# A change to a kernel

A Trainium2 kernel in raw Bass. Each change is traced through the code before it is run; then its result is given, and at the end why.

## The inputs

From the reference program:

~~~python
D_MODEL = 1024
BATCH = 1
SEQ = 256
DEPTH = 1
CHUNK = 64
N_META = 16
Q_BLOCK = 128
N_PAD = Q_BLOCK - N_META
PREFIX = N_PAD + N_META
MIX_WIDTH = D_MODEL
RET_HEADS = 4
RET_DV = (MIX_WIDTH // 2) // RET_HEADS
RET_DK = RET_DV // 2
FOX_HEADS = 8
FOX_DH = (MIX_WIDTH // 2) // FOX_HEADS
D_FF = 2816
CONV_W = 3
ROPE_BASE = 10000.0
EPS = 1e-6
NEG = -1e30
RET_QK = RET_HEADS * RET_DK
RET_V = RET_HEADS * RET_DV
FOX_W = FOX_HEADS * FOX_DH
SPLIT_POINTS = (RET_QK, 2 * RET_QK, 2 * RET_QK + RET_V, 2 * RET_QK + 2 * RET_V,
                2 * RET_QK + 2 * RET_V + FOX_W, 2 * RET_QK + 2 * RET_V + 2 * FOX_W,
                2 * RET_QK + 2 * RET_V + 3 * FOX_W)
IN_WIDTH = 2 * RET_QK + 2 * RET_V + 3 * FOX_W + FOX_HEADS
DEPTH_2 = 2
SB_HEADS = 8
SB_HEAD_DIM = 64
SB_WIDTH = SB_HEADS * SB_HEAD_DIM
CONV_CH = D_MODEL // 2
CONV_K = 31
NORM_EPS = 1e-6
LN_EPS = 1e-5
IN_SIZES = [SB_WIDTH, SB_WIDTH, SB_WIDTH, CONV_CH, CONV_CH, D_MODEL, D_MODEL]
def setup_inputs(seed=0):
    out = dict(first_inputs(seed))
    for name, value in second_inputs(seed + 1).items():
        if name != "x":
            out[name + "_2"] = value
    return out
def setup_inputs(seed=0):
    import zlib
    import numpy as np
    out = dict(_drawn_inputs(seed))
    spreads = {}
    factors = {'ret_norm_g': 5.411,
     'ffn_norm_g': 3.419,
     'conv_b': 5.02,
     'conv_b_2': 3.576,
     'conv_ln_b_2': 6.626}
    for name, (base, spread) in spreads.items():
        noise = np.random.default_rng([zlib.crc32(name.encode()), seed]).standard_normal(out[name].shape)
        drawn = base * np.exp(spread * noise) if base else spread * noise
        out[name] = __import__('jax').numpy.asarray(drawn.astype(out[name].dtype))
    for name, factor in factors.items():
        out[name] = (out[name] * factor).astype(out[name].dtype)
    return out
~~~

## The kernel

This version passes the check below. Parts that the changes do not touch are left out, as marked.

~~~python
from collections import namedtuple
from contextlib import ExitStack
import numpy as np
import concourse.bass as bass
from concourse import mybir
F32 = mybir.dt.float32
F32R = mybir.dt.float32r
ALU = mybir.AluOpType
ACT = mybir.ActivationFunctionType
P = 128
D = 1024
DC = D // P
SEQ, META = 256, 16
T = META + SEQ
FF = 2816
FC = FF // P
LAYERS = 2
RET_H, RET_DK, RET_DV, CHUNK = 4, 64, 128, 64
FOX_H, FOX_DH = 8, 64
SB_H, SB_DH = 8, 64
CONV_W, CONV_K = 3, 31
CC = 4
T_A, T_B = META - CONV_W + 1, META
HALF_D = D // 2
G_FIRST_LAST = 3 + 3 * LAYERS
LAST_SLABS, LAST_HALF = FC, FC // 2
# ... lines 27 to 57 left out
BLK = [(0, 128), (128, 256), (256, 272)]
SB_AT = [16, 288, 0]
SBW, SB_SEG = 432, 144
FOX_A, FOX_B, FOX_W = slice(0, P), slice(P, 3 * P), 3 * P
FOX_MASK = FOX_W + T
FOX_LO = slice(32, 32 + FOX_H)
RET_FROM = [0, 80, 208]
RET_AT = [0, 272, 464]
RETW = 528
# ... lines 67 to 76 left out
PRM_G = 0
PRM_RETG = 80
PRM_WFF = PRM_RETG + RET_H
PRM_CW1 = PRM_WFF + DC * FOX_H
PRM_CB1 = PRM_CW1 + FC * CONV_W
PRM_CW2 = PRM_CB1 + FC
PRM_CB2 = PRM_CW2 + LAYERS * CC * CONV_K
PRM_LNG = PRM_CB2 + LAYERS * CC
PRM_LNB = PRM_LNG + LAYERS * CC
# ... lines 86 to 94 stand in the diff
SC1["ff"] = (SC1["decay"][0], T)
SC1["fe"] = (SC1["decay"][0] + T, T)
SC1["fm"] = (SC1["decay"][0] + 2 * T, T)
SC1_CONST = SC1["prob"][0]
# ... lines 99 to 142 left out
TAPS = tap_plan()
FORGET, TURN_V = 2, 5
FOX_AT = [6, 8, 10, 12, 14]
FOX_PAIRS, TAIL = 4, 4
# ... lines 147 to 152 stand in the diff
def build(nc, hT, meta2, w8, w11, fbias, prm_d, cst1_d, cst_d, gain_d, out_d):
    ctx = ExitStack()
    with ctx:
        def sb(name, shape, dt=F32):
            return ctx.enter_context(nc.sbuf_tensor(name, shape, dt))
        def sem(name):
            return ctx.enter_context(nc.semaphore(name))
# ... lines 160 to 169 left out
        proj = sb("proj", [P, 24, T])
        vT = sb("vT", [P, 3, 512])
# ... lines 172 to 183 left out
        rinv = sb("rinv", [P, T])
        gmix = sb("gmix", [P, 2 * DC])
        ones = cst[:, 0:P]
        ident = cst[:, P:2 * P]
        signs = proj[:, RG:RG + 4, :].rearrange("p c t -> p (c t)")[:, 0:2 * P + SBW]
        minus_later, minus_ones, hide = signs[:, 0:P], signs[:, P:2 * P], signs[:, 2 * P:]
        def s1(name):
            a, n = SC1[name]
            return scr[:, a:a + n]
# ... lines 193 to 199 stand in the diff
        prob, probT, decay_a = (s1(x).rearrange("p (b n) -> p b n", b=2) for x in ("prob", "probT", "decay"))
        prob_tail = s1("prob")[:, 0:T]
        qz = s1("qz").rearrange("p (c n) -> p c n", c=CC)
        decay_b = proj[:, RET_DECAY:RET_DECAY + 4, :].rearrange("p c t -> p (c t)")[:, 0:2 * RETW].rearrange("p (b n) -> p b n", b=2)
        decays = [decay_a, decay_b]
        vT2 = [s1("prob")[:, 0:3 * P], s1("prob")[:, 3 * P:], s1("qz")[:, 0:3 * P], s1("lf")]
# ... lines 206 to 213 stand in the diff
        keep, attn = (s2(x).rearrange("p (b n) -> p b n", b=2) for x in ("keep", "attn"))
        keep_hi, keep_lo = (ax[:, k, SPARE_KEEP:SPARE_KEEP + 4, :].rearrange("p c t -> p (c t)")[:, 0:2 * SBW]
                            .rearrange("p (b n) -> p b n", b=2) for k in range(2))
# ... lines 217 to 220 left out
        flat = proj[:, :, :].rearrange("p c t -> p (c t)")
# ... lines 222 to 227 left out
        W = [ctx.enter_context(nc.psum_tensor(f"W{i}", [P, 512], F32)) for i in range(4)]
        XP = ctx.enter_context(nc.psum_tensor("XP", [P, 2, 512], F32))
        XQ = ctx.enter_context(nc.psum_tensor("XQ", [P, 2, 512], F32))
# ... lines 231 to 236 stand in the diff
        mm_done = sem("mm_done")
        evac_done = sem("evac_done")
        xh_ready, xl_ready = sem("xh_ready"), sem("xl_ready")
        sq_ready, acc_done = sem("sq_ready"), sem("acc_done")
        acc_zero = sem("acc_zero")
        stat_mm, sqrt_ready, r_ready = (sem(x) for x in ("stat_mm", "sqrt_ready", "r_ready"))
        conv_ready, act_ready = sem("conv_ready"), sem("act_ready")
        prod_ready = sem("prod_ready")
        ah_ready, al_ready = sem("ah_ready"), sem("al_ready")
        cv_first, cv_step = sem("cv_first"), sem("cv_step")
        zero_set, warm_set, rest_zero = sem("zero_set"), sem("warm_set"), sem("rest_zero")
        half_landed = sem("half_landed")
        hi_first, lo_first = sem("hi_first"), sem("lo_first")
        h_landed = [sem(f"h_landed{i}") for i in range(DC // 2)]
# ... lines 251 to 264 stand in the diff
                             "rsqrt_ready", "rn_step", "rg_ready", "ro_ready", "ro_hi", "ro_lo"))
        gain_step, gain_ready = sem("gain_step"), sem("gain_ready")
        fin_zero, fin_sq, fin_add, fin_mm, fin_sqrt, fin_ready, fin_h = (
            sem(x) for x in ("fin_zero", "fin_sq", "fin_add", "fin_mm", "fin_sqrt", "fin_ready", "fin_h"))
        meta_sq, meta_sum, meta_h, meta_hi, meta_lo = (
            sem(x) for x in ("meta_sq", "meta_sum", "meta_h", "meta_hi", "meta_lo"))
        wo_half, minus_ready = sem("wo_half"), sem("minus_ready")
        ln_high, ln_low = sem("ln_high"), sem("ln_low")
        sum_hi, sum_lo = sem("sum_hi"), sem("sum_lo")
        glu_sig, u_ready, conv_step = (sem(x) for x in ("glu_sig", "u_ready", "conv_step"))
        v2_mm, v2_ready = sem("v2_mm"), sem("v2_ready")
        z_mm, soft_step, keep_ready, cum_mm, attn_ready, o_mm, o_hi, o_lo, hide_ready, tap_first, keep_high, keep_low = (
            sem(x) for x in ("z_mm", "soft_step", "keep_ready", "cum_mm", "attn_ready", "o_mm", "o_hi", "o_lo",
                             "hide_ready", "tap_first", "keep_high", "keep_low"))
        ln_step, ln_sum, ln_mm, ln_cent, ln_sq, ln_sqrt, ln_rcp, ln_norm, ln_silu, s_hi, s_lo = (
            sem(x) for x in ("ln_step", "ln_sum", "ln_mm", "ln_cent", "ln_sq", "ln_sqrt", "ln_rcp", "ln_norm",
                             "ln_silu", "s_hi", "s_lo"))
        sig_ready, mix_ready, mix_hi, mix_lo = (
            sem(x) for x in ("sig_ready", "mix_ready", "mix_hi", "mix_lo"))
        h_turned, h_moved = sem("h_turned"), sem("h_moved")
        tok_mm, tok_res, tok_sq, pre_ready, tok_gain, tok_root, tok_ready, out_vector, out_scalar, out_sent = (
            sem(x) for x in ("tok_mm", "tok_res", "tok_sq", "pre_ready", "tok_gain", "tok_root", "tok_ready", "out_vector",
# ... lines 287 to 289 left out
            return DC * p
        def first_square(m):
            return (X[0], X[1], W[3])[m % 3][:, 0:T]
# ... lines 293 to 299 stand in the diff
            at = (0, 0, 3 * P, T)[hd]
            return X[hd][0:T - 2 * P, at:at + 64]
        POOL_ALL, SHARED, POOL_NONE = (0, 1, 2, 3), (0, 2), ()
# ... lines 303 to 308 left out
        UP1, WO1, DOWN1 = x_places(T_A, T_B), a_places(T_A), (d_places(T_B), SHARED)
# ... lines 310 to 404 left out
        def _(pool):
            def lo(g, j, place):
                pool.wait_ge(hi_ready[j], g + 1)
                pool.tensor_tensor(low(j, place), packed(j, place), high(j, place).bitcast(F32),
                                   ALU.subtract).then_inc(lo_ready[j], 1)
# ... lines 410 to 415 left out
                for j in SHARED:
                    lo(g, j, UP[0][j])
            def slab_lo(s):
# ... lines 419 to 424 stand in the diff
            pool.wait_ge(gate_step, 1)
            pool.tensor_tensor(wffr[:, 1, :], wff, wffr[:, 0, :].bitcast(F32), ALU.subtract).then_inc(gate_step, 1)
            for s in range(2, 6):
                slab_lo(s)
            pool.wait_ge(ff_step, 2)
            slab_lo(6)
            pool.wait_ge(cst_landed, 32)
            pool.tensor_copy(identr[:, :], ident).then_inc(hide_ready, 1)
            pool.tensor_copy(hider[:, :], hide).then_inc(hide_ready, 1)
            pool.tensor_copy(later_r[:, :], minus_later).then_inc(hide_ready, 1)
            pool.tensor_copy(selr[:, :], ident[0:P, 0:FOX_H]).then_inc(gate_step, 1)
            pool.wait_ge(gate_step, 3)
            pool.tensor_copy(selr[FOX_LO, :], ident[FOX_LO, FOX_LO]).then_inc(gate_step, 1)
            pool.wait_ge(gate_step, 4)
            pool.tensor_copy(tailr[:, :].rearrange("p (h q) -> p h q", h=FOX_H),
                             selr[:, :].bitcast(F32).rearrange("p (h q) -> p h q", q=1).to_broadcast(
                                 [P, FOX_H, T - 2 * P])).then_inc(mask_ready, 1)
            pool.memset(qz[:, :, :], 0.0).then_inc(qz_zero, 1)
            pool.memset(proj[:, FQ:FK + 2 * CC - 1, 0:T_A], 0.0).then_inc(q_zero, 1)
# ... lines 444 to 476 left out
        def _(act):
# ... lines 478 to 485 left out
            def sqrt_stat(p, t=0, fin=False):
                act.wait_ge(stat_mm, p + 1)
                act.activation(rinv[:, t:], X[3][:, t:T], ACT.Sqrt, scale=-1.0 / D if p > 1 else 1.0 / D,
                               bias=eps[:, 1:2] if fin else eps[:, 0:1]).then_inc(sqrt_ready, 1)
# ... lines 490 to 494 left out
            def split_x(p, m, t=0):
                act.activation(xh[:, bass.ds(m, 1), t:], h[:, bass.ds(m, 1), t:], ACT.Copy,
                               scale=prm[:, bass.ds(PRM_G + 8 * p + m, 1)]).then_inc(xh_ready, 1)
            def square(p, m, b, t=0):
                act.activation(sq[:, b, t:], h[:, bass.ds(m, 1), t:], ACT.Square).then_inc(sq_ready, 1)
            def ffn_up(g, f, p, own, nxt, conv=False, t=0, fin=False):
                ta = T_A if conv else t
                def group(i, own, nxt, first=False):
                    for j in range(4):
# ... lines 504 to 508 left out
                        if j % 2 == 0 and conv:
                            act.wait_ge(evac_done, 4 * (g + i) + j + 1)
                            act.activation(actv[:, b, t:], gate[:, b, t:T], ACT.Identity,
                                           scale=prm[:, bass.ds(PRM_CW1 + CONV_W * c, 1)],
                                           bias=prm[:, bass.ds(PRM_CB1 + c, 1)]).then_inc(cv_first, 1)
# ... lines 514 to 528 left out
                if fin:
                    act.wait_ge(fin_mm, 1)
                    act.activation(fin_r[:, T_B:], X[2][:, T_B:T], ACT.Sqrt, scale=1.0 / D,
                                   bias=eps[:, 0:1]).then_inc(fin_sqrt, 1)
# ... lines 533 to 542 left out
            def two_norms_tail(p, m, b, n):
                act.wait_ge(acc_done, DC * p + m - 1)
                act.wait_ge(evac_done, n)
                act.activation(sq[:, b, T_B:], h[:, bass.ds(m, 1), T_B:], ACT.Square,
                               scale=gmix[:, bass.ds(DC + m, 1)]).then_inc(sq_ready, 1)
# ... lines 548 to 550 left out
                act.activation(xh[:, bass.ds(m, 1), T_B:], h[:, bass.ds(m, 1), T_B:], ACT.Copy,
                               scale=gmix[:, bass.ds(m, 1)]).then_inc(xh_ready, 1)
            def meta_split(p):
                act.wait_ge(mm_done, 4 * G_DN1)
                act.wait_ge(m2_landed, 16)
                for m in range(DC):
                    act.activation(xh[:, m, 0:META], m2[:, m, :], ACT.Copy,
                                   scale=prm[:, PRM_G + DC * p + m:PRM_G + DC * p + m + 1]).then_inc(meta_hi, 1)
# ... lines 559 to 626 left out
            act.wait_ge(mm_done, 1)
# ... lines 628 to 633 left out
            def values_on_tokens(b, bank):
                act.wait_ge(vt_mm, b + 1)
                act.wait_ge(rest_zero, 1)
                r = BLK[b][1] - BLK[b][0]
                act.activation(vT[0:r, b, :], X[bank][0:r, :], ACT.Copy).then_inc(vt_ready, 1)
            def tail_query(c):
                act.wait_ge(evac_done, FQ + 2 * c + 1)
                act.wait_ge(qz_zero, 1)
                for half in range(2):
                    p0, q0, w = 64 * half, 2 * (T - 2 * P) * c + (T - 2 * P) * half, T - 2 * P
# ... lines 644 to 658 stand in the diff
                    act.activation(probT[:, 0, :], X[2][:, 0:FOX_W], ACT.Copy).then_inc(ft_ready, 1)
                else:
                    act.activation(probT, XQ[:, :, 0:FOX_W], ACT.Copy).then_inc(ft_ready, 1)
            def fox_hi(i):
                act.wait_ge(fo_mm, i + 1)
                if i == TAIL:
                    for half in range(2):
                        p0 = 64 * half
                        act.activation(ah[p0:p0 + 64, CC:DC, 2 * P:T], tail_out[p0:p0 + 64, :, half, :],
                                       ACT.Copy).then_inc(fo_hi, 1)
                else:
                    act.activation(ah[:, CC + i, 0:2 * P].rearrange("p (b n) -> p b n", b=2), fox_out,
                                   ACT.Copy).then_inc(fo_hi, 1)
            def ret_decay(hd):
# ... lines 673 to 679 stand in the diff
                act.wait_ge(rt_mm, hd + 1)
                if hd == 0:
                    act.wait_ge(rs_ready, 3)
                act.activation(vT2[hd], X[2][:, 0:3 * P], ACT.Copy).then_inc(rt_ready, 1)
            def ret_square(hd):
                act.wait_ge(ro_mm, hd + 1)
                act.activation(proj[:, RET_O + hd, :], X[3][:, 0:T], ACT.Copy).then_inc(ro_copy, 1)
                act.activation(proj[:, RET_SQ + hd, :], X[3][:, 0:T], ACT.Square).then_inc(ro_sq, 1)
            def ret_sqrt(hd):
                act.wait_ge(rv_mm, hd + 1)
                act.activation(X[hd % 2][:, 0:T], X[hd % 2][:, 0:T], ACT.Sqrt, scale=1.0 / RET_DV,
                               bias=eps[:, 0:1]).then_inc(rsqrt_ready, 1)
            for s in range(4 * N_QKV1):
                if s - 3 in FOX_AT:
                    fox_probT(FOX_AT.index(s - 3))
                if s == TURN_V + 1:
                    for b, bank in enumerate((0, 1, 3)):
# ... lines 697 to 702 stand in the diff
                if s:
                    kind = (first_x(s + 3) if s + 3 < 4 * N_QKV1 else WO1, POOL_ALL)
                    hi_ahead(s // 4, s % 4, kind, kind)
                if s == 2:
                    act.preload_act_table_set("natural_log_exp_and_others")
                if s == 3:
                    act.wait_ge(ff_step, 1)
                    act.wait_ge(fb_landed, 16)
                    act.activation(fe_s, ff_s, ACT.Abs, bias=fb_s).then_inc(ff_log, 1)
                    act.wait_ge(ff_log, 1)
                    act.activation(fe_s, fe_s, ACT.Exp, scale=-1.0).then_inc(ff_log, 1)
                    act.wait_ge(ff_log, 2)
                    act.activation(X[3][0:FOX_H, 0:T], fe_s, ACT.Ln, bias=1.0).then_inc(ff_log, 1)
# ... lines 716 to 751 left out
            def mixer(g, l, p, t):
                def first_tap(c):
                    act.wait_ge(u_ready, CC * l + c + 1)
                    act.activation(y[:, c, t:], u[:, c, t:T], ACT.Identity,
                                   scale=prm[:, PRM_CW2 + CC * CONV_K * l + CONV_K * c:PRM_CW2 + CC * CONV_K * l + CONV_K * c + 1],
                                   bias=prm[:, PRM_CB2 + CC * l + c:PRM_CB2 + CC * l + c + 1]).then_inc(tap_first, 1)
# ... lines 758 to 838 left out
                for c in range(CC):
                    act.wait_ge(ln_norm, CC * l + c + 1)
                    act.activation(y[:, c, t:], y[:, c, t:], ACT.Silu, scale=prm[:, PRM_LNG + CC * l + c:PRM_LNG + CC * l + c + 1],
                                   bias=prm[:, PRM_LNB + CC * l + c:PRM_LNB + CC * l + c + 1]).then_inc(ln_silu, 1)
# ... lines 843 to 872 left out
            def token_root(b):
# ... lines 874 to 876 left out
                act.activation(tok_rec[:, b:b + 1], tok_sum[:, k:k + 1], ACT.Sqrt, scale=1.0 / D,
                               bias=tok_pre[:, 2 * b:2 * b + 1]).then_inc(tok_root, 1)
            def token_scale(b):
                act.wait_ge(tok_ready, b + 1)
                act.wait_ge(tok_gain, b + 1)
                act.activation(scaled_t[:, b, 0:CC, :], htok[:, 0:CC, b, :], ACT.Copy,
                               scale=tok_rec[:, b:b + 1]).then_inc(out_scalar, 1)
# ... lines 884 to 902 left out
        def _(dve):
# ... lines 904 to 915 left out
            def scaled(out, bank, n, t=0):
                dve.wait_ge(mm_done, n)
                return dve.tensor_tensor(out, W[bank][:, t:T], rinv[:, t:], ALU.mult)
# ... lines 919 to 1020 left out
            def gains():
                last, first = (prm[:, PRM_G + DC * k:PRM_G + DC * k + DC] for k in (G_FIRST_LAST, 2))
# ... lines 1023 to 1071 left out
            def first_out_proj(g, p, t):
                def add(m):
# ... lines 1074 to 1113 left out
            def lo_part(j, half):
# ... lines 1115 to 1119 left out
                dve.tensor_tensor(low(j, place, a, e), packed(j, place, a, e), high(j, place, a, e).bitcast(F32),
                                  ALU.subtract).then_inc(lo_ready[j] if half else lo_first, 1)
            dve.wait_ge(prm_landed, 16)
            dve.tensor_tensor(wffg[:, :, :], wff_s[:, :, :],
                              prm[:, PRM_G:PRM_G + DC].rearrange("p (k n) -> p k n", n=1).to_broadcast([P, DC, FOX_H]),
                              ALU.mult).then_inc(wffg_ready, 1)
# ... lines 1126 to 1130 left out
                    lo_part(0, 1)
                dve.wait_ge(h_landed[m // 2], 16)
                take_lo(0, m)
            lo_part(1, 0)
# ... lines 1135 to 1142 stand in the diff
                dve.wait_ge(ff_step, 1)
                dve.wait_ge(fb_landed, 16)
                dve.tensor_scalar(fm_s, ff_s, fb_s, 0.0, ALU.add, ALU.min).then_inc(ff_step, 1)
# ... lines 1146 to 1183 stand in the diff
                dve.wait_ge(fp_step, i + 1)
                if i == TAIL:
                    dve.tensor_scalar(prob_tail, X[0][:, 0:T], rsinv[:, 0, 0:1], None, ALU.mult).then_inc(fp_ready, 1)
                    return
                for b, cols in enumerate((FOX_A, FOX_B)):
                    w = P * (b + 1)
                    dve.tensor_tensor(prob[:, :, cols], XP[:, :, cols], rsinv[:, :, b:b + 1].to_broadcast([P, 2, w]),
                                      ALU.mult).then_inc(fp_ready, 1)
            def fox_lo(i):
                if i == TAIL:
                    for half in range(2):
                        p0 = 64 * half
                        dve.wait_ge(fo_hi, FOX_PAIRS + half + 1)
                        dve.tensor_tensor(al[p0:p0 + 64, CC:DC, 2 * P:T], tail_out[p0:p0 + 64, :, half, :],
                                          ah[p0:p0 + 64, CC:DC, 2 * P:T].bitcast(F32), ALU.subtract).then_inc(fo_lo, 1)
                    return
                dve.wait_ge(fo_hi, i + 1)
# ... lines 1201 to 1207 left out
            def rotary(k, s, dst):
                t = first_token(s)
                a, part = W[s % 4][:, t:T], proj[:, s, t:]
# ... lines 1211 to 1215 left out
                if s % 2:
# ... lines 1217 to 1220 left out
                    dve.tensor_tensor(proj[:, dst + 1, t:], a, proj[:, s - 1, t:], ALU.add).then_inc(evac_done, 2)
            def ret_weights(i):
# ... lines 1223 to 1225 left out
                dve.scalar_tensor_tensor(d[:, :, 0:n], (XP, XQ)[i][:, :, 0:n], RET_DK ** -0.5, d[:, :, 0:n], ALU.mult,
                                         ALU.mult).then_inc(rs_ready, 1)
            def ret_last_weights():
                dve.wait_ge(rs_mm, 2)
                for hd in (2, 0, 1, 3):
                    d = decays[hd // 2][0:T - 2 * P, hd % 2, RET_AT[2]:RETW]
                    dve.scalar_tensor_tensor(d, ret_last(hd), RET_DK ** -0.5, d, ALU.mult, ALU.mult).then_inc(rs_ready, 1)
            def ret_norm(hd):
# ... lines 1234 to 1236 left out
                dve.scalar_tensor_tensor(proj[:, RET_O + hd, :], proj[:, RET_O + hd, :], prm[:, PRM_RETG + hd:PRM_RETG + hd + 1],
                                         X[hd % 2][:, 0:T], ALU.mult, ALU.mult).then_inc(rn_step, 1)
            for s in range(4 * N_QKV1):
# ... lines 1240 to 1250 stand in the diff
                    fox_lo(FOX_AT.index(s - 4))
                if s == RET_V + RET_H - 1:
                    fox_lo(TAIL)
# ... lines 1254 to 1258 left out
                if s == RET_T + 1:
# ... lines 1260 to 1262 left out
                if RQ <= s < RV:
                    rotary((s - RQ) // 2, s, ROTQ if s < RK else ROTK)
                else:
                    if s == FQ:
                        dve.wait_ge(q_zero, 1)
# ... lines 1268 to 1274 stand in the diff
                    forget_logs()
            ret_norm(RET_H - 1)
            def ret_gate(hd):
                dve.wait_ge(rn_step, 2 * hd + 2)
                dve.wait_ge(rg_ready, hd + 1)
                dve.tensor_tensor(proj[:, RET_O + hd, T_A:], proj[:, RET_O + hd, T_A:], ret_silu(hd),
                                  ALU.mult).then_inc(ro_ready, 1)
            def ret_lo(hd):
                dve.wait_ge(ro_hi, hd + 1)
                dve.tensor_tensor(al[:, hd, :], proj[:, RET_O + hd, :], ah[:, hd, :].bitcast(F32),
                                  ALU.subtract).then_inc(ro_lo, 1)
# ... lines 1286 to 1435 left out
            def token_residual(b, first, n):
                bank = X[0] if first % CC else W[2 * b + first // CC]
                part = bank[:, 0:P * n].rearrange("p (m n) -> p m n", n=P)
# ... lines 1439 to 1482 left out
        def _(pe):
# ... lines 1484 to 1486 left out
            def slab(g, j, rhs, out, at=0, start=True, stop=True, each=None):
                places, low_first, pairs = rhs
                pe.wait_ge(lo_ready[j], g + 1)
                for k, (mh, ml) in enumerate(pairs):
# ... lines 1491 to 1493 left out
                    first, last = start and k == 0, stop and k == len(pairs) - 1
# ... lines 1495 to 1566 left out
            def last_down(g, f):
                def products(n, b, half, a=0, e=HALF_D):
                    out = X[0][:, 0:e - a] if a else W[2 * b + half][:, 0:e]
                    for k in range(2):
# ... lines 1571 to 1573 left out
                        first, last = n % LAST_HALF == 0 and k == 0, n % LAST_HALF == LAST_HALF - 1 and k == 1
# ... lines 1575 to 1616 left out
            def mm(out, lhsT, rhs, start):
                return pe.matmul(out, lhsT, rhs, start=start, stop=True, skip_group_check=True)
# ... lines 1619 to 1630 left out
            def first_slab():
# ... lines 1632 to 1650 left out
                ins.then_inc(mm_done, 1)
                gates.then_inc(ff_mm, 1)
            def second_slab():
                for half in range(2):
# ... lines 1655 to 1657 left out
                        pe.wait_ge(lo_first, 3)
                    for k in range(half * DC // 2, (half + 1) * DC // 2):
                        wh, wl = weights(1, first_x(1)[1], k)
                        pe.matmul(W[1][:, 0:T], wh, xh[:, k, :], start=k == 0, stop=False, skip_group_check=True)
# ... lines 1662 to 1683 stand in the diff
                    pe.wait_ge(fp_ready, 2 * c)
                pe.wait_ge(evac_done, FK + 2 * c + 1)
                q, k = proj[:, FQ + 2 * c, :], proj[:, FK + 2 * c, :]
                for half in range(2):
                    sel = selr[:, 2 * c + half:2 * c + half + 1].to_broadcast([P, P])
                    own = X[half][:, 0:FOX_W].rearrange("p (s n) -> p s n", n=P)[:, 0:3:2, :]
                    masks = fmaskr[:, 0:FOX_W].rearrange("p (s n) -> p s n", n=P)[:, 0:3:2, :]
                    mm(own, identr[:, :], masks, True)
                    mm(X[half][:, 0:FOX_W], sel, csums, False)
                for b, cols in enumerate((FOX_A, FOX_B)):
                    for half in range(2):
                        p = slice(64 * half, 64 * half + 64)
                        ins = mm(X[half][:, cols], q[p, P * b:P * b + P], k[p, 0:P * (b + 1)], False)
                ins.then_inc(fl_mm, 1)
# ... lines 1698 to 1704 stand in the diff
                for c in range(CC):
                    rows = slice(32 * c, 32 * c + 32)
                    ins = mm(out[rows, :], qz[:, c, rows], proj[:, FK + 2 * c, :], False)
                ins.then_inc(fl_mm, 1)
            def fox_turn(i):
                if i:
                    pe.wait_ge(fo_lo, i)
                pe.wait_ge(fp_ready, 2 * i + 2)
                for half in range(2):
                    for k in range(3):
                        ins = pe.transpose(X[2 + half][:, P * k:P * k + P], prob[:, half, P * k:P * k + P], ident)
                ins.then_inc(ft_mm, 1)
            def tail_turn():
                pe.wait_ge(fo_lo, FOX_PAIRS)
                pe.wait_ge(fp_ready, 2 * FOX_PAIRS + 1)
                for b, (a, e) in enumerate(BLK):
                    ins = pe.transpose(X[2][0:e - a, P * b:P * b + P], prob_tail[:, a:e], ident)
                ins.then_inc(ft_mm, 1)
            def fox_values(c):
                pe.wait_ge(ft_ready, c + 1)
                for half in range(2):
                    p0 = 64 * half
                    mm(X[2][p0:p0 + 64, FOX_W:], vT[:, 0, P * c + p0:P * c + p0 + 64], probT[:, half, 0:P], True)
                for b in range(2):
                    for half in range(2):
                        p0 = 64 * half
# ... lines 1731 to 1750 stand in the diff
                    ins.then_inc(vt_mm, 1)
            def ret_turn(hd):
                pe.wait_ge(evac_done, RV + hd + 1)
                if hd == 0:
                    pe.wait_ge(rs_ready, 2)
                else:
                    pe.wait_ge(rt_ready, hd)
                    pe.wait_ge(rs_ready, 6)
                for b, (a, e) in enumerate(BLK):
                    ins = pe.transpose(X[2][0:e - a, P * b:P * b + P], proj[:, RV + hd, a:e], ident)
                ins.then_inc(rt_mm, 1)
            def ret_products(b, out):
                a, e = BLK[b]
                for part in range(2):
                    for hd in range(RET_H):
                        p0 = 32 * hd
# ... lines 1767 to 1780 left out
            def ret_values(hd):
# ... lines 1782 to 1785 left out
                if hd == RET_H - 1:
                    pe.wait_ge(fo_lo, FOX_PAIRS + 2)
# ... lines 1788 to 1791 left out
            def ret_sums(hd):
                pe.wait_ge(ro_sq, hd + 1)
                if hd >= 2:
                    pe.wait_ge(rn_step, 2 * hd - 2)
                mm(X[hd % 2][:, 0:T], ones, proj[:, RET_SQ + hd, :], True).then_inc(rv_mm, 1)
            pe.wait_ge(warm_set, 1)
            keep_warm(WARM_UP)
            for s in range(4 * N_QKV1):
# ... lines 1800 to 1802 left out
                    second_slab()
                else:
                    project(s // 4, s % 4, x_rhs(first_token(s)), t=first_token(s))
# ... lines 1806 to 1815 stand in the diff
                if s == FOX_AT[TAIL]:
                    tail_logits()
                if s - 2 in FOX_AT[:FOX_PAIRS]:
                    fox_turn(FOX_AT.index(s - 2))
                if s == FOX_AT[TAIL] + 2:
# ... lines 1821 to 1828 stand in the diff
                    ret_turn(s - RET_T)
                if s == RET_S:
                    ret_scores()
                if s == RET_T:
# ... lines 1833 to 1835 left out
            fox, ret = a_rhs(T_A, *range(CC, DC)), a_rhs(T_A, *range(CC))
            fox_ret = a_rhs(T_A, *range(CC, DC), *range(CC))
            pe.wait_ge(fo_lo, FOX_PAIRS + 2)
            for c in range(4):
                emptied(4 * G_WO1 + c - 3)
                ins = slab(G_WO1, c // 2, fox, W[c][:, T_A:T], at=CC * (c % 2), stop=False)
                if c % 2:
                    ins.then_inc(mm_done, 1)
# ... lines 1844 to 1851 left out
            def mixer(g, l, t):
                def scores(c):
# ... lines 1854 to 1863 left out
                    for b in range(3):
                        a, w = P * b, T - P * b
                        for bank in range(2):
                            p0 = 64 * bank
                            ins = mm(X[bank][:, SB_AT[b]:SB_AT[b] + w], kpad[p0:p0 + 64, c, a:a + P], proj[p0:p0 + 64, QQ + c, a:T], False)
                    ins.then_inc(z_mm, 1)
                def sums(c):
# ... lines 1871 to 1881 left out
                    for bank in range(2):
                        both = X[bank][:, mid:SBW].rearrange("p (s n) -> p s n", n=SB_SEG)[:, :, P:SB_SEG]
# ... lines 1884 to 1886 left out
                def values(c):
# ... lines 1888 to 1892 left out
                    for b in range(3):
                        skip = 0 if b else t
                        for bank in range(2):
                            p0 = 64 * bank
# ... lines 1897 to 1961 left out
def down_slabs(w):
    rows = w.reshape(FC, P, D)
    return [tiles(rows[half::2].reshape(HALF * P, D), c) for c in chunk_cols(0, DC) for half in range(2)]
def token_slabs(w):
    pairs = w.reshape(LAST_HALF, 2, P, D)
    return [np.concatenate([pair[0, :, a:a + HALF_D], pair[1, :, a:a + HALF_D]], 1) for a in (0, HALF_D) for pair in pairs]
def branch_slabs(w):
    cols = chunk_cols(0, DC)
    return [np.concatenate([tiles(w, cols[2 * j]), tiles(w, cols[2 * j + 1])], 1) for j in range(4)]
def chunked(v):
    return np.asarray(v).reshape(-1, P).T
def constants():
    i = np.arange(P)
    ident = np.eye(P)
    later_than = (i[:, None] >= i[None, :])
    unseen = np.ones((P, SBW))
    for b, (a, e) in enumerate(BLK):
# ... lines 1979 to 1985 stand in the diff
    dist = np.full((P, RETW), 1e5)
    for b, (a, e) in enumerate(BLK):
        s, t = a + i[:, None], np.arange(RET_FROM[b], T)[None, :]
        seen = ((s + PAD) // CHUNK <= (t + PAD) // CHUNK) & (s < T)
        dist[:, RET_AT[b]:RET_AT[b] + T - RET_FROM[b]] = np.where(seen, np.abs(t - s), 1e5)
    half = RET_DK // 2
# ... lines 1992 to 1998 stand in the diff
    from concourse.bass_utils import run_bass_kernel_spmd
    a = {k: np.asarray(v) for k, v in inputs.items()}
    w_in = a["w_in"][0]
    at = np.cumsum([0, 256, 256, 512, 512, 512, 512, 512])
    order = chunk_cols(at[6], CC) + interleaved(chunk_cols(at[4], CC), chunk_cols(at[5], CC)) + half_heads(at[0]) + half_heads(at[1]) + chunk_cols(at[2], 8)
    s8 = [tiles(w_in, c) for c in order]
    w_out = np.roll(a["w_out"][0], D // 2, axis=0)
    cols = chunk_cols(0, DC)
    for rows in (w_out[:D // 2], w_out[D // 2:]):
        s8 += [np.concatenate([tiles(rows, cols[2 * j]), tiles(rows, cols[2 * j + 1])], 1) for j in range(2)]
    s8 += [tiles(w_out, c) for c in cols[4:]]
    s8 += [tiles(a["w_up"][0], c) for c in interleaved(chunk_cols(0, FC), chunk_cols(FF, FC))]
    s11 = down_slabs(a["w_down"][0])
    for l in range(LAYERS):
        for f in ("ffn1", "ffn2"):
            up = [tiles(w, c) for c in chunk_cols(0, FC) for w in (a[f + "_w_gate_2"][l], a[f + "_w_up_2"][l])]
            if f == "ffn2":
                w = a["w_in_2"][l]
                cols = (interleaved(chunk_cols(1536, 4), chunk_cols(2048, 4)) + chunk_cols(1024, 4)
# ... lines 2018 to 2036 left out
    first, every = constants()
    arrays = {
# ... lines 2039 to 2046 left out
        "gain": np.tile(a["final_norm_2"].reshape(1, DC, P), (P, 1, 1)),
# ... lines 2048 to 2057 left out
~~~

## The check

Each version is built for the chip and then run in the instruction-level simulator with its race detector on. The run must end, and the outputs must be finite and agree with the reference within bounds. A version can fail by a data race, a semaphore race, a deadlock, NaN or inf, wrong values, a read of memory that it has not written, or a refusal by the build. The simulator fills memory that was never written with NaN and refuses most reads of bytes that still belong to an earlier tile.

## Change 1, to the kernel above

~~~diff
--- before.py
+++ after.py
@@ -86,9 +86,9 @@
 PRM_N = PRM_LNB + LAYERS * CC
 o = 0
 SC1 = {}
-for name, n in [("later", T), ("mask", FOX_MASK), ("dist", RETW), ("cos", T), ("sin", T), ("prob", 2 * FOX_W),
+for name, n in [("mask", FOX_MASK), ("dist", RETW), ("cos", T), ("sin", T), ("prob", 2 * FOX_W),
                 ("probT", 2 * FOX_W), ("decay", 2 * RETW), ("qz", CC * P), ("wffg", DC * FOX_H),
-                ("fbias", 1), ("lf", 3 * P), ("mx", 6), ("nmx", 4), ("rsum", 4), ("rinv", 4)]:
+                ("fbias", 1), ("lf", 3 * P), ("nmx", 4), ("rsum", 4), ("rinv", 4)]:
     SC1[name] = (o, n)
     o += n
 SC1_N = o
@@ -147,6 +147,7 @@
 RET_S, RET_T, RET_V, RET_SUM = 17, 18, 19, 20
 WARM_UP = 3
 FV, FQ, FK, RQ, RK, RV, RG = 0, 4, 5, 12, 14, 16, 20
+FOX_QUERIES = range(FQ, FK + 2 * CC - 1, 2)
 ROTQ, ROTK, RET_O, RET_DECAY, RET_SQ = 0, 2, 12, 4, 8
 SPARE_SUM, SPARE_MASK, SPARE_KEEP = 8, 9, 16
 VV, QQ, GSB, GCV = 0, 4, 8, 16
@@ -193,7 +194,7 @@
         def s2(name):
             a, n = SC2[name]
             return scr[:, a:a + n]
-        later, fmask, dist, cos, sin = (s1(x) for x in ("later", "mask", "dist", "cos", "sin"))
+        fmask, dist, cos, sin = (s1(x) for x in ("mask", "dist", "cos", "sin"))
         spare = ax[:, 0, SPARE_MASK:SPARE_MASK + 4, :].rearrange("p c t -> p (c t)")
         fmaskr, csums = spare[:, 0:FOX_MASK], spare[:, FOX_MASK:FOX_MASK + FOX_W]
         csumr = ah[0:P, SPARE_SUM, :]
@@ -206,8 +207,7 @@
         wffg = s1("wffg").rearrange("p (k n) -> p k n", k=DC)
         wff_s = prm[:, PRM_WFF:PRM_WFF + DC * FOX_H].rearrange("p (k n) -> p k n", k=DC)
         ff_s, fe_s, fm_s, fb_s = (s1(x)[0:FOX_H, :] for x in ("ff", "fe", "fm", "fbias"))
-        lf_s = s1("lf").rearrange("p (b r n) -> p b r n", b=3, r=P // FOX_H)
-        mx, nmx, rsum, rsinv = (s1(x).rearrange("p (b n) -> p b n", b=2) for x in ("mx", "nmx", "rsum", "rinv"))
+        nmx, rsum, rsinv = (s1(x).rearrange("p (b n) -> p b n", b=2) for x in ("nmx", "rsum", "rinv"))
         kpad = s2("kpad").rearrange("p (c n) -> p c n", c=CC)
         u = s2("u").rearrange("p (c n) -> p c n", c=CC)
         y = s2("y").rearrange("p (c n) -> p c n", c=CC)
@@ -231,6 +231,7 @@
         X = [XP[:, 0, :], XP[:, 1, :], XQ[:, 0, :], XQ[:, 1, :]]
         fox_out = XQ[:, :, FOX_W:]
         tail_out = XQ[:, 1, FOX_W:].rearrange("p (c h q) -> p c h q", c=CC, h=2)
+        tail_rows = probT[:, 1, 0:P]
         raw_landed = [sem(f"raw_landed{j}") for j in range(4)]
         hi_ready = [sem(f"hi_ready{j}") for j in range(4)]
         lo_ready = [sem(f"lo_ready{j}") for j in range(4)]
@@ -251,14 +252,15 @@
         prm_landed, late_landed, cst_landed, c1_landed, m2_landed = (
             sem(x) for x in ("prm_landed", "late_landed", "cst_landed", "c1_landed", "m2_landed"))
         fb_landed, q_zero, eps_set = sem("fb_landed"), sem("q_zero"), sem("eps_set")
-        wffg_ready, ff_mm, ff_step, ff_log, lt_mm, lf_ready, c_mm, c_ready = (
-            sem(x) for x in ("wffg_ready", "ff_mm", "ff_step", "ff_log", "lt_mm", "lf_ready", "c_mm", "c_ready"))
+        wffg_ready, ff_mm, ff_step, ff_log, csum_zero, c_ready = (
+            sem(x) for x in ("wffg_ready", "ff_mm", "ff_step", "ff_log", "csum_zero", "c_ready"))
         vt_mm, vt_ready, rt_mm, rt_ready = (sem(x) for x in ("vt_mm", "vt_ready", "rt_mm", "rt_ready"))
         mask_ready, gate_step, qz_zero, qz_ready, lf_zero = (
             sem(x) for x in ("mask_ready", "gate_step", "qz_zero", "qz_ready", "lf_zero"))
-        fl_mm, fl_max, fl_exp, fp_step, fp_ready, ft_mm, ft_ready, fo_mm, fo_hi, fo_lo, fl_step = (
+        fl_mm, fl_max, fl_exp, fp_step, fp_ready, ft_mm, ft_ready, fo_mm, fo_hi, fo_lo = (
             sem(x) for x in ("fl_mm", "fl_max", "fl_exp", "fp_step", "fp_ready", "ft_mm", "ft_ready", "fo_mm",
-                             "fo_hi", "fo_lo", "fl_step"))
+                             "fo_hi", "fo_lo"))
+        tail_mm, tail_ready = sem("tail_mm"), sem("tail_ready")
         rot_scale, rot_step, rot_ready = sem("rot_scale"), sem("rot_step"), sem("rot_ready")
         rs_mm, rd_ready, rs_ready, ro_mm, ro_copy, ro_sq, rv_mm, rsqrt_ready, rn_step, rg_ready, ro_ready, ro_hi, ro_lo = (
             sem(x) for x in ("rs_mm", "rd_ready", "rs_ready", "ro_mm", "ro_copy", "ro_sq", "rv_mm",
@@ -293,7 +295,7 @@
         def gated(b, conv, t):
             return prod[:, b, t:] if conv else W[2 * b + 1][:, t:T]
         def first_token(s):
-            return T_A if s in range(FQ, FK + 2 * CC - 1, 2) or RQ <= s < RK or s >= RG else 0
+            return T_A if s in FOX_QUERIES or RQ <= s < RK or s >= RG else 0
         def ret_silu(hd):
             return (XQ[:, 0, T_A:T], XQ[:, 1, T_A:T], XP[:, 0, T_A:T], XP[:, 1, T_A:T])[hd]
         def ret_last(hd):
@@ -419,6 +421,8 @@
                 lo(s // 4, s % 4, first_x(s)[s % 4])
             for k, value in enumerate((EPS, EPS * EPS, LN_EPS)):
                 pool.memset(eps[:, k:k + 1], value).then_inc(eps_set, 1)
+            pool.memset(csums.bitcast(F32), 0.0).then_inc(csum_zero, 1)
+            pool.memset(csumr.bitcast(F32), 0.0).then_inc(csum_zero, 1)
             wff = prm[:, PRM_WFF:PRM_WFF + DC * FOX_H]
             pool.wait_ge(prm_landed, 16)
             pool.tensor_copy(wffr[:, 0, :], wff).then_inc(gate_step, 1)
@@ -644,15 +648,16 @@
                     act.activation(qz[p0:p0 + 64, c, q0:q0 + w], proj[p0:p0 + 64, FQ + 2 * c, 2 * P:T],
                                    ACT.Copy).then_inc(qz_ready, 1)
             def fox_exp(i):
-                act.wait_ge(fl_max, i + 1)
                 if i == TAIL:
-                    act.activation(X[0][:, 0:T], X[0][:, 0:T], ACT.Exp, bias=nmx[:, 0, 0:1], scale=FOX_DH ** -0.5,
+                    act.wait_ge(fl_max, 2 * FOX_PAIRS + 1)
+                    act.activation(X[0][:, 0:T], X[0][:, 0:T], ACT.Exp, bias=nmx[:, 0, 0:1],
                                    accum_out=rsum[:, 0, 0:1]).then_inc(fl_exp, 1)
                     return
+                act.wait_ge(fl_max, 2 * i + 2)
                 for half in range(2):
                     for b, cols in enumerate((FOX_A, FOX_B)):
                         act.activation(XP[:, half, cols], XP[:, half, cols], ACT.Exp, bias=nmx[:, half, b:b + 1],
-                                       scale=FOX_DH ** -0.5, accum_out=rsum[:, half, b:b + 1]).then_inc(fl_exp, 1)
+                                       accum_out=rsum[:, half, b:b + 1]).then_inc(fl_exp, 1)
             def fox_probT(i):
                 act.wait_ge(ft_mm, i + 1)
                 if i == TAIL:
@@ -673,7 +678,7 @@
                 if hd == 0:
                     act.wait_ge(c1_landed, 16)
                 elif hd == 2:
-                    act.wait_ge(fl_max, FOX_PAIRS + 1)
+                    act.wait_ge(fl_max, 2 * FOX_PAIRS + 1)
                 act.activation(decays[hd // 2][:, hd % 2, :], dist, ACT.Exp,
                                scale=float(np.log1p(-2.0 ** (-5.0 - hd)))).then_inc(rd_ready, 1)
             def ret_vT(hd):
@@ -697,6 +702,9 @@
                         values_on_tokens(b, bank)
                 if RET_T < s <= RET_T + RET_H:
                     ret_vT(s - RET_T - 1)
+                if s == RET_T + 2:
+                    act.wait_ge(tail_mm, 1)
+                    act.activation(tail_rows, X[2][:, FOX_W:], ACT.Copy).then_inc(tail_ready, 1)
                 if s == 2:
                     act.wait_ge(eps_set, 3)
                     sqrt_stat(0)
@@ -1135,8 +1143,6 @@
             lo_part(1, 1)
             for m in range(DC):
                 add_square(0, m, m % 2, first=m == 0)
-            def rows(b):
-                return BLK[b][1] - BLK[b][0]
             def forget_gates():
                 dve.wait_ge(ff_mm, 1)
                 dve.tensor_tensor(ff_s, X[2][0:FOX_H, 0:T], rinv[0:FOX_H, :], ALU.mult).then_inc(ff_step, 1)
@@ -1146,38 +1152,31 @@
             def forget_logs():
                 dve.wait_ge(ff_log, 3)
                 dve.wait_ge(ff_step, 2)
-                dve.tensor_tensor(ff_s, fm_s, X[3][0:FOX_H, 0:T], ALU.subtract).then_inc(ff_step, 1)
-            def forget_tokens():
-                dve.wait_ge(lt_mm, 1)
+                dve.tensor_tensor(X[3][0:FOX_H, 0:T], X[3][0:FOX_H, 0:T], fm_s, ALU.subtract).then_inc(ff_step, 1)
+                dve.wait_ge(ff_step, 3)
                 dve.wait_ge(lf_zero, 1)
-                for b in range(3):
-                    both = X[2][0:rows(b), FOX_H * b:FOX_H * b + FOX_H].rearrange("p (r n) -> p r n", r=1)
-                    dve.tensor_scalar(lf_s[0:rows(b), b, 0:5:4, :], both.to_broadcast([rows(b), 2, FOX_H]),
-                                      -1.0 / FOX_DH ** -0.5, None, ALU.mult).then_inc(lf_ready, 1)
+                dve.tensor_tensor_scan(X[2][0:FOX_H, 0:T], X[3][0:FOX_H, 0:T], s1("lf")[0:FOX_H, 0:T], 0.0, ALU.add,
+                                       ALU.add).then_inc(ff_step, 1)
             def forget_parts():
-                dve.wait_ge(c_mm, 1)
-                for b, cols in enumerate((FOX_A, FOX_B)):
-                    dve.tensor_copy(csums[:, cols], X[2][0:P, 0:P * (b + 1)]).then_inc(c_ready, 1)
-                dve.wait_ge(c_ready, 2)
-                for b, cols in enumerate((FOX_A, FOX_B)):
-                    dve.tensor_tensor(csums[FOX_LO, cols], X[2][FOX_LO, 0:P * (b + 1)], csums[FOX_LO, cols].bitcast(F32),
+                dve.wait_ge(ff_step, 4)
+                dve.wait_ge(csum_zero, 2)
+                parts = (csums[:, FOX_A], csums[:, FOX_B], csumr)
+                widths = (P, 2 * P, T)
+                for part, w in zip(parts, widths):
+                    dve.tensor_copy(part[0:FOX_H, :], X[2][0:FOX_H, 0:w]).then_inc(c_ready, 1)
+                dve.wait_ge(c_ready, 3)
+                for part, w in zip(parts, widths):
+                    dve.tensor_tensor(part[FOX_LO, :], X[2][0:FOX_H, 0:w], part[0:FOX_H, :].bitcast(F32),
                                       ALU.subtract).then_inc(c_ready, 1)
-                dve.tensor_copy(csumr, X[2][0:P, 0:T]).then_inc(c_ready, 1)
-                dve.wait_ge(c_ready, 5)
-                dve.tensor_tensor(csumr[FOX_LO, :], X[2][FOX_LO, 0:T], csumr[FOX_LO, :].bitcast(F32),
-                                  ALU.subtract).then_inc(c_ready, 1)
             def fox_max(i):
                 dve.wait_ge(fl_mm, i + 1)
                 if i == TAIL:
-                    dve.tensor_reduce(mx[:, 0, 0:1], X[0][:, 0:T], mybir.AxisListType.X, ALU.max).then_inc(fl_step, 1)
-                    dve.wait_ge(fl_step, 2 * i + 1)
-                    dve.tensor_scalar(nmx[:, 0, 0:1], mx[:, 0, 0:1], -FOX_DH ** -0.5, None, ALU.mult).then_inc(fl_max, 1)
+                    dve.tensor_reduce(nmx[:, 0, 0:1], X[0][:, 0:T], mybir.AxisListType.X, ALU.max,
+                                      negate=True).then_inc(fl_max, 1)
                     return
                 for b, cols in enumerate((FOX_A, FOX_B)):
-                    dve.tensor_reduce(mx[:, :, b:b + 1], XP[:, :, cols].rearrange("p h (k n) -> p h k n", k=1),
-                                      mybir.AxisListType.X, ALU.max).then_inc(fl_step, 1)
-                dve.wait_ge(fl_step, 2 * i + 2)
-                dve.tensor_scalar(nmx, mx[:, :, 0:2], -FOX_DH ** -0.5, None, ALU.mult).then_inc(fl_max, 1)
+                    dve.tensor_reduce(nmx[:, :, b:b + 1], XP[:, :, cols].rearrange("p h (k n) -> p h k n", k=1),
+                                      mybir.AxisListType.X, ALU.max, negate=True).then_inc(fl_max, 1)
             def fox_probs(i):
                 dve.wait_ge(fl_exp, 4 * i + (1 if i == TAIL else 4))
                 dve.reciprocal(rsinv, rsum).then_inc(fp_step, 1)
@@ -1240,11 +1239,10 @@
                 if s == 0:
                     norm_factor(0)
                     dve.wait_ge(r_ready, 1)
+                if s == TURN_V - 1:
+                    forget_parts()
                 if s == TURN_V:
-                    forget_tokens()
                     rotary_scales()
-                if s == TURN_V + 1:
-                    forget_parts()
                 if s - 2 in FOX_AT:
                     fox_probs(FOX_AT.index(s - 2))
                 if s - 4 in FOX_AT[:FOX_PAIRS]:
@@ -1268,7 +1266,12 @@
                     if s == RG:
                         dve.wait_ge(minus_ready, 1)
                     t = first_token(s)
-                    scaled(proj[:, s, t:], s % 4, s + 1, t).then_inc(evac_done, 1)
+                    if s in FOX_QUERIES:
+                        dve.wait_ge(mm_done, s + 1)
+                        dve.scalar_tensor_tensor(proj[:, s, t:], W[s % 4][:, t:T], FOX_DH ** -0.5, rinv[:, t:], ALU.mult,
+                                                 ALU.mult).then_inc(evac_done, 1)
+                    else:
+                        scaled(proj[:, s, t:], s % 4, s + 1, t).then_inc(evac_done, 1)
                 if s == 2:
                     forget_gates()
                 if s == 3:
@@ -1662,22 +1665,10 @@
                         pe.matmul(W[1][:, 0:T], wh, xl[:, k, :], start=False, stop=False, skip_group_check=True)
                         ins = pe.matmul(W[1][:, 0:T], wl, xh[:, k, :], start=False, stop=k == DC - 1, skip_group_check=True)
                 ins.then_inc(mm_done, 1)
-            def forget_turn():
-                pe.wait_ge(ff_step, 3)
-                for b, (a, e) in enumerate(BLK):
-                    ins = mm(X[2][0:e - a, FOX_H * b:FOX_H * b + FOX_H], ff_s[:, a:e], ident[0:FOX_H, 0:FOX_H], b == 0)
-                ins.then_inc(lt_mm, 1)
-            def forget_sums():
-                pe.wait_ge(lf_ready, 3)
-                pe.wait_ge(c1_landed, 16)
-                for b, (a, e) in enumerate(BLK):
-                    ins = mm(X[2][0:P, a:T], lf_s[:, b, :, :].rearrange("p r n -> p (r n)"),
-                             later[:, 0:T - a], b == 0)
-                ins.then_inc(c_mm, 1)
             def fox_logits(c):
                 if c == 0:
                     pe.wait_ge(vt_ready, 3)
-                    pe.wait_ge(c_ready, 4)
+                    pe.wait_ge(c_ready, 6)
                     pe.wait_ge(hide_ready, 3)
                     pe.wait_ge(mask_ready, 2)
                 else:
@@ -1698,7 +1689,6 @@
             def tail_logits():
                 pe.wait_ge(fp_ready, 2 * FOX_PAIRS)
                 pe.wait_ge(qz_ready, 2 * CC)
-                pe.wait_ge(c_ready, 6)
                 out = X[0][:, 0:T]
                 mm(out, identr[:, :], fmaskr[:, FOX_W:], True)
                 mm(out, tailr[:, :], csumr, False)
@@ -1731,20 +1721,21 @@
                         ins = mm(X[3][p0:p0 + 64, FOX_W:], vT[:, b, P * c + p0:P * c + p0 + 64],
                                  probT[:, half, P * (b + 1):P * (b + 2)], b == 0)
                 ins.then_inc(fo_mm, 1)
-            def tail_values(c):
-                pe.wait_ge(rs_ready, 6 if c else 2)
-                if c >= 2:
-                    pe.wait_ge(ro_sq, c - 1)
-                w = 2 * (T - 2 * P)
+            def tail_values():
+                pe.wait_ge(rs_ready, 6)
+                pe.wait_ge(rt_ready, 1)
                 for b in range(3):
-                    for half in range(2):
-                        p0, q0, q1 = 64 * half, w * c + w // 2 * half, w * c + w // 2 * (half + 1)
-                        ins = mm(X[3][p0:p0 + 64, FOX_W + q0:FOX_W + q1], vT[:, b, P * c + p0:P * c + p0 + 64],
-                                 probT[:, 0, P * b + q0:P * b + q1], b == 0)
-                if c == CC - 1:
-                    ins.then_inc(fo_mm, 1)
+                    for c in range(CC):
+                        rows = slice(32 * c, 32 * c + 32)
+                        ins = mm(X[2][rows, FOX_W:], probT[:, 0, P * b + 32 * c:P * b + 32 * c + 32], vT[:, b, P * c:P * c + P], b == 0)
+                ins.then_inc(tail_mm, 1)
+            def tail_back():
+                pe.wait_ge(tail_ready, 1)
+                pe.wait_ge(ro_sq, 1)
+                pe.transpose(X[3][:, FOX_W:], tail_rows, ident).then_inc(fo_mm, 1)
             def fox_turn_v():
                 pe.wait_ge(evac_done, FV + CC)
+                pe.wait_ge(ff_step, 4)
                 for b, bank in enumerate((0, 1, 3)):
                     for c in range(CC):
                         ins = turn(X[bank], c, proj[:, FV + c, :], b)
@@ -1806,10 +1797,7 @@
                 if s == FORGET:
                     pe.wait_ge(cst_landed, 32)
                     stat(0)
-                if s == TURN_V - 1:
-                    forget_turn()
                 if s == TURN_V:
-                    forget_sums()
                     fox_turn_v()
                 if s in FOX_AT[:FOX_PAIRS]:
                     fox_logits(FOX_AT.index(s))
@@ -1821,8 +1809,10 @@
                     tail_turn()
                 if s - 3 in FOX_AT[:FOX_PAIRS]:
                     fox_values(FOX_AT.index(s - 3))
-                if RET_T <= s < RET_T + CC:
-                    tail_values(s - RET_T)
+                if s == RET_T + 1:
+                    tail_values()
+                if s == RET_T + 2:
+                    tail_back()
                 if RET_V <= s < RET_V + RET_H:
                     ret_values(s - RET_V)
                 if RET_T <= s < RET_T + RET_H:
@@ -1979,7 +1969,6 @@
         key, query = P * b + i[:, None], np.arange(P * b, T)[None, :]
         unseen[:, SB_AT[b]:SB_AT[b] + T - P * b] = ~((key < query) & (key < T))
     every = np.concatenate([np.ones((P, P)), ident, -1.0 * later_than, -np.ones((P, P)), NEG * unseen], 1)
-    later = (i[:, None] <= np.arange(T)[None, :])
     keys, rows = np.arange(T)[None, :], np.concatenate([i, i + P, 2 * P + i % (T - 2 * P)])
     mask = np.concatenate([np.where(keys[:, 0:w] <= rows[P * b:P * b + P, None], 0.0, HIDDEN)
                            for b, w in enumerate((P, 2 * P, T))], 1)
@@ -1992,7 +1981,7 @@
     inv = 1.0 / (np.float32(10000.0) ** (np.arange(half, dtype=np.float32) / np.float32(half)))
     ang = (np.arange(T, dtype=np.float32)[None, :] + np.float32(PAD)) * inv.astype(np.float32)[:, None]
     ang = np.tile(ang, (RET_H, 1)).astype(np.float32)
-    first = np.concatenate([later, mask, dist, np.cos(ang), np.sin(ang)], 1)
+    first = np.concatenate([mask, dist, np.cos(ang), np.sin(ang)], 1)
     return first.astype(np.float32), every.astype(np.float32)
 def kernel(**inputs):
     import concourse.bacc as bacc
~~~

### Trace

1. Hunks in order.
- `SC1` drops `later` and `mx`; later offsets move down. `FOX_QUERIES` = 4, 6, 8, 10.
- The `later`, `lf_s` and `mx` views go. `tail_rows = probT[:, 1, 0:P]` is new.
- Semaphores: `csum_zero`, `tail_mm`, `tail_ready` come; `lt_mm`, `lf_ready`, `c_mm`, `fl_step` go.
- Pool zeroes `csums` and `csumr`.
- ScalarE: `fl_max` thresholds change, Exp loses its scale, and X[2] is copied to `tail_rows` at s = 20.
- VectorE: a scan replaces the PE cumulative sum, `forget_parts` moves to s = 4, reductions negate, and queries are scaled at evacuation.
- PE: `forget_turn` and `forget_sums` go, `fox_turn_v` waits on `ff_step`, `c_ready` becomes 6, and the tail values become row products plus a transpose.
- Host: `later` leaves `first`.

2. Layout. `first` is now mask, dist, cos, sin, the same order as the leading `SC1` names, and `SC1_CONST = SC1["prob"][0]` follows them. `ff`, `fe`, `fm` take 3*272 = 816 columns of `decay`'s 1056. Space shrinks. The dram declaration is left out.

3. Sign and scale of the gate. The old value was `fm_s - Ln`, then times -8, summed, then times 1/8 in Exp. The new value is `Ln - fm_s`, summed, with no Exp scale. Both add minus the cumulative log gate per key. The q.k part gets its 1/8 from `scalar_tensor_tensor(... FOX_DH ** -0.5, rinv ...)` for s = 4, 6, 8, 10. The tail inherits it, since `qz` is copied from `proj[:, FQ + 2 * c]`. The mask term is no longer divided by 8, so it hides at least as strongly. `negate=True` stores -max, which is the bias Exp needs. The values agree.

4. Scan operands. `X[3][0:FOX_H, 0:T]` is the one PSUM tensor input and `s1("lf")[0:FOX_H, 0:T]` is in SBUF. The PSUM page of the Trainium skill warns against two PSUM tensor inputs; that case is absent here and in both subtractions. The output X[2] is fp32, 272 columns, inside one bank. Add/add with 0.0 and a zero stream is a running sum. Is `lf` zero there? The memset is left out, but the old product read all 128 rows of every `lf_s` block while only some columns were written, so it needed zeros everywhere, and `lf_zero` is still awaited. Its 272 columns fit in 384.

5. `ff_step` by hand: `ff_s` makes 1, `fm_s` 2, the X[3] subtraction 3, the scan 4. `forget_logs` waits 2 and `ff_log` 3, then 3 before the scan, so its same-engine read is guarded. `forget_parts` waits 4. The scan overwrites X[2] after the gate read that raised step 1. The PE's next X[3] write, in `fox_turn_v`, waits `ff_step` 4. While it writes banks 0, 1 and 3, VectorE may read X[2], another bank. The first later X[2] write by PE follows `fox_logits(0)`, which waits `c_ready` 6.

6. `c_ready`: three copies make 3 and three subtractions 6. Widths 128, 256 and 272 match `FOX_A`, `FOX_B` and `csumr`. Each subtraction reads PSUM and SBUF at partition 0 and writes partitions 32 to 39. The VectorE page's hang condition concerns two SBUF tensor inputs in different quadrants; there is only one here. Does another row stay unwritten, making 0 times NaN in the selector product? Rows 8-31 and 40-127 come from the Pool memsets, both counted by `csum_zero`, and `dve.wait_ge(csum_zero, 2)` precedes the copies. `selr` has ones only at rows 0-7 and 32-39, so high plus low is added.

7. Could that new wait block? The memsets precede Pool's waits on `prm_landed` and `ff_step` 2, so the new wait of VectorE at s = 4 needs nothing that stands behind them. No cycle. The memset writes an F32 view of memory that PE later reads as F32R. Zero is exact in either; whether a builder check objects is not shown.

8. Removed PE waits: `ff_step` 3 is subsumed by 4. `c1_landed` guarded `later`. The mask operand still has `mask_ready` 2. `rotary_scales` already preceded `forget_parts` in the old order, so it never depended on the wait behind `c_mm`. Overwriting `ff`/`fm` with `decay_a` comes from ScalarE; if it follows s = 6, `vt_mm` carries `ff_step` 4. The call place is left out.

9. `fl_max`: pair 0 gives 1, 2 and Exp waits 2; pair 3 gives 7, 8 and waits 8; the tail gives 9 and both waiters ask 9. Reusing `nmx` for pair i+1 needs `fl_mm`, behind `fp_ready 2 * c`, behind all four Exps of pair i.

10. Tail shapes. For c = 0..3, lhsT is `probT[:, 0, P*b+32c : +32]`, K = 128 and M = 32; rhs is 128 columns of `vT`. Output rows 32c to 32c+31 are one quadrant, with b = 0 starting each. `start` clears bits only in its own quadrant, so the c-inner loop keeps the other sums. Row 32c+16h+q, column 64h'+d. The transpose puts that at X[3][64h'+d, 384+32c+16h+q], and `tail_out` with `(c h q)` reads partitions 64*half with the matching h. The unwanted cross halves are never read. Block 2's rows above 15 meet `vT` rows zeroed under `rest_zero`.

11. X[2] columns 384 to 511 before that write: `fox_out` readers finish by `fo_lo` 4, awaited in `tail_turn`. `ret_last(2)` reads X[2] at 384, and all four last weights are done at `rs_ready` 6. ScalarE's `ret_vT(0)` read ends at `rt_ready` 1. Both are awaited. The copy of `probT` precedes `ret_vT(0)` on ScalarE's in-order queue.

12. Is X[2] read by ScalarE while PE writes it at s = 20? At s = 19 PE does `tail_values`, then `ret_turn(1)`. ScalarE at s = 20 runs `ret_vT(1)`, then copies `tail_rows` after `tail_mm`. PE's `ret_turn(2)` comes after `tail_back`, whose `pe.wait_ge(tail_ready, 1)` ends that read first. `tail_rows` overwrites `probT` half 1, last read by `fox_values(3)`, earlier on PE than `tail_mm`.

13. X[3]: `tail_back` waits `ro_sq` 1, after which both reads of head 0 are over. `fo_mm` reaches 5 earlier, at s = 20 instead of 21. Could `fox_hi(TAIL)` now meet `ret_values(1)` or `(2)` in the bank? Its place in ScalarE's queue is left out and unchanged. If it stands behind `ret_square(2)`, `ro_mm` 3 puts both products behind it. If it stood earlier, the old code would already have had `ret_values(2)` loose against it. `ret_values(3)` still waits `fo_lo` 6.

14. Deadlock at s = 19/20: the old PE already waited `rs_ready` 6 and `rt_ready` 1 at s = 19 and `rt_ready` 2 at s = 20. `tail_ready` needs only `ret_vT(1)` plus `tail_mm`, both from PE work of s = 19. No cycle.

15. Weighing: no printed line gives a fault. The riskiest access is the new use of X[2] columns 384 and up beside `ret_turn`, closed by `pe.wait_ge(rt_ready, 1)` and `pe.wait_ge(tail_ready, 1)`. Residual doubt lies in the F32 memset feeding F32R products and in unprinted queue places. A pass is expected.

Verdict before the run: it passes the check (chance of passing: 77 in 100).

### Result

The version passed the check. It also gave the right result on a Trainium2 chip.

## Why change 1 passed

A near version failed with a data race:

~~~text
PsumBankConflict: PSUM bank conflict (core 0): PE WRITE(XQ) and the earlier Activation READ(XQ) both use PSUM bank 6, partitions 0-31, and nothing orders them: the earlier instruction is Activation instruction #88 and engine PE is only synchronized with Activation instructions through #86.
Prior Instruction I-1536 : ACT Activation wait:S[rs_ready]>=3 out=[dt.float32@scr_set+1728:[[5560, 128], [1, 384]]] in=[dt.float32@XQ_set:[[1024, 128], [1, 384]], 0, 1, 0] func=ActivationFunctionType.Copy  update:S[rt_ready]++1
[cut]
~~~

From that version to this one:

~~~diff
--- before.py
+++ after.py
@@ -1153,8 +1153,8 @@
                 dve.wait_ge(ff_log, 3)
                 dve.wait_ge(ff_step, 2)
-                dve.tensor_tensor(X[3][0:FOX_H, 0:T], fm_s, X[3][0:FOX_H, 0:T], ALU.subtract).then_inc(ff_step, 1)
+                dve.tensor_tensor(X[3][0:FOX_H, 0:T], X[3][0:FOX_H, 0:T], fm_s, ALU.subtract).then_inc(ff_step, 1)
                 dve.wait_ge(ff_step, 3)
                 dve.wait_ge(lf_zero, 1)
-                dve.tensor_tensor_scan(X[2][0:FOX_H, 0:T], X[3][0:FOX_H, 0:T], s1("lf")[0:FOX_H, 0:T], 0.0, ALU.subtract,
+                dve.tensor_tensor_scan(X[2][0:FOX_H, 0:T], X[3][0:FOX_H, 0:T], s1("lf")[0:FOX_H, 0:T], 0.0, ALU.add,
                                        ALU.add).then_inc(ff_step, 1)
             def forget_parts():
@@ -1724,4 +1724,5 @@
             def tail_values():
                 pe.wait_ge(rs_ready, 6)
+                pe.wait_ge(rt_ready, 1)
                 for b in range(3):
                     for c in range(CC):
~~~

The riskiest new access is `tail_values`, which writes `X[2][rows, FOX_W:]`, while ScalarE's `ret_vT(0)` reads `X[2][:, 0:3 * P]`. Columns 384 to 511 and 0 to 383 do not overlap but share a PSUM bank. The rule, stated by the PSUM skill page and enforced by the message, is that two engines must be ordered per bank and quadrant, not per address.

`pe.wait_ge(rt_ready, 1)` keeps it right, because `ret_vT(0)` raises `rt_ready` when its copy completes. The near version lacked that line. Its message names the pair: PE WRITE(XQ) in bank 6, partitions 0-31, which fits the first `rows` slice, against Activation instruction #88. That instruction waits `rs_ready` >= 3, copies 384 columns and increments `rt_ready`, so it is `ret_vT(0)`. PE was synchronized only through #86. The remaining wait, `rs_ready` 6, counts VectorE's weights and says nothing about ScalarE's copy.

The kernel before change 1 wrote its tail values to `X[3]`, and its next X[2] write, `ret_turn(1)`, already waited `rt_ready` 1.

The second use of the bank is also closed. ScalarE's copy to `tail_rows` waits `tail_mm`, and PE waits `tail_ready` in `tail_back` before `ret_turn(2)`. The PSUM page reports that such overlaps raise an error on trn2; the near version on a chip is not run.

The trace in hindsight. The forecast was right. Step 11 decided it: it names ScalarE's `ret_vT(0)` read of X[2] and the wait on `rt_ready` 1, the line the near version lacks. Step 12 closes the second use of that bank. The pass settles step 7's doubt about the F32 memset under F32R products: no build check refused it. Steps 4, 8 and 13 leaned on left-out lines: the `lf` memset, the place of the `ret_decay` calls, and the place of `fox_hi(TAIL)`; no fault was reported at any of them.

To carry over. When a matmul output moves to unused columns of a PSUM bank, list every other engine's read or write of any column in that bank and quadrant, and check for each earlier one that a wait that proves it complete, on its own semaphore or on one raised behind it (as `fo_lo` 4 does for the `fox_out` readers), or a draining barrier, precedes the first write, and that each later one is ordered behind the moved write.
